# A change to a kernel

A Trainium2 kernel in Tile. Each change is traced through the code before it is run; then its result is given, and at the end why.

## The inputs

From the reference program:

~~~python
D_MODEL = 1024
BATCH = 1
SEQ = 512
DEPTH = 1
D_CONV = D_MODEL // 2
CONV_WIDTH = 31
GROUP_DIM = 64
N_HEADS = 8
N_KV_HEADS = 2
HEAD_DIM = 64
D_ATTN = N_HEADS * HEAD_DIM
D_KV = N_KV_HEADS * HEAD_DIM
WINDOW = 128
BLOCK = 128
D_IN = 2 * D_CONV + D_ATTN + 2 * D_KV
N_GROUPS = 4
EXPERTS_PER_GROUP = 8
N_EXPERTS = N_GROUPS * EXPERTS_PER_GROUP
TOP_K = 2
D_EXPERT = D_MODEL // 4
ALPHA = (2.0 * DEPTH) ** 0.25
BETA = (8.0 * DEPTH) ** -0.25
EPS = 1e-5
NEG_INF = -1e30
kernel_name = "hymba_conformer_swa_sink_hmoe_deepnorm_adaln"
_drawn_inputs = setup_inputs
def setup_inputs(seed: int = 0) -> dict:
    key = jax.random.key(seed)
    ks = jax.random.split(key, 32)
    L, D = DEPTH, D_MODEL
    nrm = lambda k, shp, s: jax.random.normal(k, shp, jnp.float32) * s
    col_scale = jnp.concatenate([
        jnp.full((2 * D_CONV,), BETA), jnp.ones((D_ATTN + D_KV,)), jnp.full((D_KV,), BETA)])
    return {
        "x": nrm(ks[0], (BATCH, SEQ, D), 1.0),
        "c": nrm(ks[1], (BATCH, D), 1.0),
        "w_ada": nrm(ks[2], (L, D, 6 * D), 0.5 * D ** -0.5),
        "b_ada": nrm(ks[3], (L, 6 * D), 0.02),
        "w_in": nrm(ks[4], (L, D, D_IN), D ** -0.5) * col_scale,
        "b_in": nrm(ks[5], (L, D_IN), 0.02),
        "conv_w": nrm(ks[6], (L, CONV_WIDTH, D_CONV), CONV_WIDTH ** -0.5),
        "conv_b": nrm(ks[7], (L, D_CONV), 0.02),
        "conv_ln_g": 1.0 + nrm(ks[8], (L, D_CONV), 0.02),
        "conv_ln_b": nrm(ks[9], (L, D_CONV), 0.02),
        "conv_out_g": 1.0 + nrm(ks[10], (L, D_CONV), 0.02),
        "sinks": nrm(ks[11], (L, N_HEADS), 0.5),
        "attn_out_g": 1.0 + nrm(ks[12], (L, D_ATTN), 0.02),
        "w_out": nrm(ks[13], (L, D_CONV + D_ATTN, D), (D_CONV + D_ATTN) ** -0.5 * BETA),
        "b_out": nrm(ks[14], (L, D), 0.02),
        "ln1_g": 1.0 + nrm(ks[15], (L, D), 0.02),
        "ln1_b": nrm(ks[16], (L, D), 0.02),
        "w_router_group": nrm(ks[17], (L, D, N_GROUPS), D ** -0.5),
        "b_router_group": nrm(ks[18], (L, N_GROUPS), 0.01),
        "w_router_expert": nrm(ks[19], (L, D, N_EXPERTS), D ** -0.5),
        "b_router_expert": nrm(ks[20], (L, N_EXPERTS), 0.01),
        "w_gate": nrm(ks[21], (L, N_EXPERTS, D, D_EXPERT), D ** -0.5 * BETA),
        "w_up": nrm(ks[22], (L, N_EXPERTS, D, D_EXPERT), D ** -0.5 * BETA),
        "w_down": nrm(ks[23], (L, N_EXPERTS, D_EXPERT, D), D_EXPERT ** -0.5 * BETA),
        "ln2_g": 1.0 + nrm(ks[24], (L, D), 0.02),
        "ln2_b": nrm(ks[25], (L, D), 0.02),
    }
def setup_inputs(seed=0):
    import zlib
    import numpy as np
    out = dict(_drawn_inputs(seed))
    spreads = {}
    factors = {'b_ada': 4.806,
     'b_in': 5.545,
     'conv_b': 7.882,
     'conv_ln_g': 8.0,
     'conv_ln_b': 8.0,
     'conv_out_g': 8.0,
     'sinks': 8.0,
     'attn_out_g': 8.0,
     'b_out': 8.0,
     'ln1_g': 2.848,
     'ln1_b': 2.85,
     'w_router_group': 4.556,
     'b_router_group': 8.0,
     'w_router_expert': 4.519,
     'b_router_expert': 8.0,
     'w_gate': 4.15,
     'w_up': 3.991,
     'w_down': 4.012,
     'ln2_g': 2.859,
     'ln2_b': 2.806}
    for name, (base, spread) in spreads.items():
        noise = np.random.default_rng([zlib.crc32(name.encode()), seed]).standard_normal(out[name].shape)
        drawn = base * np.exp(spread * noise) if base else spread * noise
        out[name] = __import__('jax').numpy.asarray(drawn.astype(out[name].dtype))
    for name, factor in factors.items():
        out[name] = (out[name] * factor).astype(out[name].dtype)
    return out
~~~

## The kernel

This version passes the check below. Parts that the changes do not touch are left out, as marked.

~~~python
from contextlib import ExitStack
import concourse.bass as bass
import concourse.tile as tile
from concourse import mybir
from concourse.masks import make_identity
from concourse._compat import with_exitstack
F32 = mybir.dt.float32
F32R = mybir.dt.float32r
BF = mybir.dt.bfloat16
F16 = mybir.dt.float16
I32 = mybir.dt.int32
U32 = mybir.dt.uint32
AF = mybir.ActivationFunctionType
ALU = mybir.AluOpType
ET = mybir.EngineType
AX = mybir.AxisListType
P = 128
SEQ = 512
D = 1024
NB = 4
KD = 8
NE = 32
FE = 256
DC = 512
TAPS = 31
ALPHA = 2.0 ** 0.25
# ... lines 27 to 30 left out
def hymba_block(ctx, tc, x, c, w_ada, b_ada, w_in, b_in, conv_w, conv_b, conv_ln_g, conv_ln_b,
                conv_out_g, sinks, attn_out_g, w_out, b_out, ln1_g, ln1_b, w_rg, b_rg, w_re, b_re,
                w_gate, w_up, w_down, ln2_g, ln2_b, out, dbg=None):
    nc = tc.nc
    x, out = x[0], out[0]
    w_ada, b_ada, w_in, w_out = w_ada[0], b_ada[0], w_in[0], w_out[0]
    w_gate, w_up, w_down = w_gate[0], w_up[0], w_down[0]
    dbg = dbg or {}
    def pool(name, bufs=1, **kw):
# ... lines 40 to 46 stand in the diff
    mid = ExitStack()
    pm_ = mid.enter_context(tc.tile_pool(name="mid", bufs=1))
    p1 = ExitStack()
    ph = p1.enter_context(tc.tile_pool(name="ph", bufs=1, side="right"))
    pc1 = p1.enter_context(tc.tile_pool(name="cst1", bufs=1, side="right"))
    inp = ExitStack()
    pi = inp.enter_context(tc.tile_pool(name="inp", bufs=1, side="right"))
    def psA(name):
        return ps.tile([P, 512], F32, tag="A", name=name, bufs=4)
    def psB(name):
        return ps.tile([P, 512], F32, tag="B", name=name, bufs=2)
    def pstp(name):
        return ps.tile([P, 512], F32, tag="tp", name=name, bufs=2)
    def w4(name, dt=F32):
        return pr.tile([P, D], dt, tag="w4", name=name, bufs=4)
    def k2(name, dt=F32):
        return ph.tile([P, 512], dt, tag="k2", name=name, bufs=3)
    def bcast(ap, n):
        return bass.AP(tensor=ap.tensor, offset=ap.offset, ap=[[0, n]] + [list(a) for a in ap.ap])
    V, S, G = nc.vector, nc.scalar, nc.gpsimd
    class InOrder:
        def matmul(self, *a, **kw):
            return tc.keep_in_program_order(nc.tensor.matmul(*a, **kw))
        def transpose(self, *a, **kw):
            return tc.keep_in_program_order(nc.tensor.transpose(*a, **kw))
    T = InOrder()
    class Ring:
        def __init__(self, chunks):
            self.ck, self.n, self.todo, self.out, self.end = chunks, len(chunks), [], 0, 0
        def push(self, key, load):
            self.todo.append((key, load))
            self.pump()
        def pump(self):
# ... lines 80 to 86 stand in the diff
            self.end += n
            self.pump()
    ck = {}
    RW, RS = Ring((0, 1, 2)), Ring((4, 5, 6, 3, 7))
# ... lines 91 to 97 stand in the diff
    nrow = [0]
    small_loads = []
    def later_load(dst, src):
        small_loads.append((dst, src))
    def some(n):
        for _ in range(min(n, len(small_loads))):
            nc.sync.dma_start(*small_loads.pop(0))
    def stage_rows(key, src, n):
        r = nrow[0]
        rows[key] = r
        nrow[0] += n
        later_load(stg[r:r + n, :], src)
# ... lines 110 to 115 left out
    for key, src in (("bq", b_in[0, 1024:1536]), ("ag", attn_out_g[0])):
        r = nrow[0]
        rows[key] = r
        nrow[0] += 4
        later_load(stg[r:r + 4, :].rearrange("j (s c) -> j s c", s=2), src.rearrange("(s j c) -> j s c", s=2, j=4))
    cws = k2("cws")[0:TAPS, :]
    later_load(cws, conv_w[0])
    bm = pc1.tile([P, 2, 512], F32, tag="bm", name="bm")
    G.memset(bm, 0.0)
# ... lines 125 to 140 left out
    def load_ada0(i, h):
        def go(t):
            src = w_ada[4 * h * P:4 * (h + 1) * P, 0:2048].rearrange("(kk p) (v q n) -> p kk v q n", kk=4, v=2, q=4)
# ... lines 144 to 149 left out
    def load_in(c0, c1=None):
# ... lines 151 to 160 left out
    def load_quarter(i):
        cs = slice(i * 256, (i + 1) * 256)
# ... lines 163 to 177 left out
    ident = cst.tile([P, P], F32, name="ident")
# ... lines 179 to 187 left out
    gsc = pc1.tile([P, 1], F32, name="gsc")
    V.memset(gsc, 1.0)
    V.memset(gsc[0:64, :], 1.0 / ALPHA)
    on512 = pc1.tile([P, P], F32, name="on512")
    V.memset(on512, 1.0 / DC)
    onesb = pc1.tile([P, P], BF, name="onesb")
    V.memset(onesb, 1.0)
    triu = pc1.tile([P, P], BF, name="triu")
    G.affine_select(out=triu, in_=onesb, pattern=[[1, P]], compare_op=ALU.is_gt, fill=0.0,
                    base=0, channel_multiplier=-1)
    maskf = k2("maskf")[:, 0:256]
    V.memset(maskf, 0.0)
    G.affine_select(out=maskf[:, 0:128], in_=maskf[:, 0:128], pattern=[[1, P]],
                    compare_op=ALU.is_gt, fill=BIGN, base=0, channel_multiplier=-1)
    G.affine_select(out=maskf[:, 128:256], in_=maskf[:, 128:256], pattern=[[-1, P]],
                    compare_op=ALU.is_ge, fill=BIGN, base=0, channel_multiplier=1)
    maskb = pc1.tile([P, 256], BF, name="maskb")
    G.tensor_copy(maskb, maskf)
    iota1 = cst.tile([P, 800], F16, name="iota1")
    G.iota(iota1, pattern=[[1, 800]], base=0, channel_multiplier=0, allow_small_or_imprecise_dtypes=True)
    iota0 = pc1.tile([P, 32], F32, name="iota0")
    G.iota(iota0, pattern=[[1, 32]], base=0, channel_multiplier=0, allow_small_or_imprecise_dtypes=True)
    epst = pc1.tile([P, 1], F32, name="epst")
    V.memset(epst, EPS)
    mhalf = cst.tile([P, 1], F32, name="mhalf")
# ... lines 213 to 219 stand in the diff
    V.tensor_copy(colc, tp[:, 0:24])
    sil = pc1.tile([P, KD], F32, name="sil")
    S.activation(sil, colc[:, 0:KD], AF.Sigmoid)
    V.tensor_mul(sil, sil, colc[:, 0:KD])
    crep = pc1.tile([P, KD, 32], F32, tag="crep", name="crep")
    V.tensor_copy(crep, sil[:, :, None].to_broadcast([P, KD, 32]))
    bsc1 = pc1.tile([P, KD], F32, name="bsc1")
    V.tensor_scalar(bsc1, colc[:, 16:24], 1.0, None, op0=ALU.add)
    col = pc1.tile([P, 64], F32, name="col")
    cw = pc1.tile([P, NB, 32], F32, name="cw")
    def C(key, i=0, n=1):
        r = rows[key] + i
        return col[:, r:r + n]
    def columns():
        tp = pstp("tp_stg")
        T.transpose(tp[:, 0:64], stg, ident[0:64, 0:64])
        V.tensor_copy(col, tp[:, 0:64])
        tp = pstp("tp_cw")
        for g in range(4):
            T.transpose(tp[:, g * 32:g * 32 + TAPS], cws[:, g * P:(g + 1) * P], ident[:TAPS, :TAPS])
        V.tensor_copy(cw[:, :, 0:TAPS], tp[:, :P].rearrange("p (g t) -> p g t", t=32)[:, :, 0:TAPS])
    xT = ph.tile([P, KD, SEQ], F32, tag="b16", name="xT", bufs=1)
    def x_t(k):
        tp = pstp("tp_x")
        for b in range(NB):
            T.transpose(tp[:, b * P:(b + 1) * P], xacc[:, b, k * P:(k + 1) * P], ident)
        (V.tensor_copy if k % 2 else S.copy)(xT[:, k, :], tp)
    def ada0(acc, i, h):
        t = ck["a0", i, h].rearrange("p (kk n) -> p kk n", kk=4)
        for j in range(4):
            T.matmul(acc[j * 32:(j + 1) * 32, :], crep[:, 4 * h + j, :], t[:, j, :], start=h == 0, stop=h == 1,
                     tile_position=(0, j * 32))
# ... lines 252 to 254 left out
    def finish0(acc, i):
        ms = pi.tile([P, 512], F32, tag="ms0", name="ms0")
        V.tensor_copy(ms, acc)
        pc = pstp("pc0")[:, 0:4]
# ... lines 259 to 286 left out
    def split(u, a):
# ... lines 288 to 291 left out
        for i, src in enumerate(srcs):
            cs = slice(i * w, (i + 1) * w)
# ... lines 294 to 299 left out
    def split4(u, i):
        src = units[u][1]()[0][:, 2 * i:2 * i + 2, :]
# ... lines 302 to 342 left out
    held = {}
    def post_ua(g, acc):
        held[g] = acc
    def post_ub(g, acc):
        sg = pm_.tile([P, 512], F32, tag="sg", name="sg", bufs=2)
        S.activation(sg, acc, AF.Sigmoid, bias=C("bu", 4 + g))
# ... lines 349 to 358 left out
        S.activation(kT, acc, AF.Identity, bias=C("bkv", 0))
    def post_v(acc):
        vT = pm_.tile([P, 512], F32, tag="sg", name="vT", bufs=2)
        S.activation(vT, acc, AF.Identity, bias=C("bkv", 1))
        held["v"] = vT
        RW.done()
    def v_t():
        tp = pstp("tp_v")
# ... lines 367 to 464 left out
    T = nc.tensor
# ... lines 466 to 481 left out
    pr0 = rws.enter_context(tc.tile_pool(name="rows0", bufs=1, side="right", reuse_waits="tile"))
    row = {}
    att = ExitStack()
    pa_ = att.enter_context(tc.tile_pool(name="att", bufs=1, reuse_waits="tile"))
    def load_wo(o):
        def go(t):
# ... lines 488 to 490 left out
            else:
                wv = w_out[512:1024, :].rearrange("(s j c) n -> s c j n", s=2, j=4)
# ... lines 493 to 504 left out
        S.activation(rt, rt, AF.Exp, scale=-0.5)
# ... lines 506 to 548 left out
        V.scalar_tensor_tensor(rs, rs, EPS, rs, op0=ALU.mult, op1=ALU.mult)
    def weights_t(b):
        k0 = keys(b)[0]
        ex = st_[b, "ex"]
        for kt in range(k0, 2):
            for s in range(2):
                tp = pstp("tp_p")
# ... lines 556 to 599 left out
    def conv_var():
        pv = pstp("lnv")
# ... lines 602 to 607 left out
    def conv_silu():
        for g in range(4):
            S.activation(y[:, g, :], y[:, g, :], AF.Silu, bias=C("cbb", g), scale=C("cg", g))
    def conv_squares():
        for g in range(4):
            S.activation(vp[:, g, 0:512], y[:, g, :], AF.Square)
# ... lines 614 to 616 left out
    def conv_rms():
        pms = []
        for g in range(4):
            pms.append(psA("rm"))
            T.matmul(pms[g], bd, vp[:, g, 0:512], start=True, stop=True)
        for g in range(4):
            rt = rstd(pms[g], "rtr")
            V.scalar_tensor_tensor(y[:, g, :], y[:, g, :], C("cog", g), rt, op0=ALU.mult, op1=ALU.mult)
# ... lines 625 to 633 stand in the diff
    step(1)
    v_t()
    side = [
        lambda: fill(5, 99),
        lambda: (fill(99, 99), denominators(0)),
        lambda: (conv_sum(y, G), step(2), weights_t(0), conv_mean(), conv_centre()),
        lambda: (conv_squares(), values(0), denominators(1), conv_var()),
        lambda: (weights_t(1), att_rms(0), conv_scale()),
        lambda: (step(99), values(1), conv_silu(), exp_table(), att_out(0)),
    ]
    for t in range(6):
        exponentials(*divmod(t, 2))
        side[t]()
# ... lines 647 to 655 stand in the diff
    rws4 = cst.tile([16, P], F32, name="rws4")
    for i, src in enumerate((flat[1, 1024:2048], ln1_b[0])):
        nc.sync.dma_start(rws4[8 * i:8 * i + 8, :], src.rearrange("(k p) -> k p", p=P))
    sh2 = pc1.tile([P, KD], F32, name="sh2")
    sc2 = pc1.tile([P, KD], F32, name="sc2")
    nc.sync.dma_start(sh2, flat[0, 1024:2048].rearrange("(p k) -> p k", k=KD))
    nc.sync.dma_start(sc2, flat[1, 0:1024].rearrange("(p k) -> p k", k=KD))
    Gc = cst.tile([P, KD], F32, name="Gc")
    Bc = cst.tile([P, KD], F32, name="Bc")
    csb = pc1.tile([P, 40], F32, name="csb")
    V.tensor_scalar(sc2, sc2, 1.0, None, op0=ALU.add)
# ... lines 667 to 669 left out
    def router_rows():
        pl = pstp("tp_rb")
        for i, c_ in enumerate((Bc, Gc)):
            for k in range(KD):
                T.matmul(pl[0:1, i * 40:(i + 1) * 40], c_[:, k:k + 1], wr[:, k, :], start=k == 0, stop=k == KD - 1)
        rw2 = pc1.tile([1, 80], F32, name="rw2")
        V.tensor_scalar(rw2, pl[0:1, 0:80], float(DC), None, op0=ALU.mult)
        return rw2
    def router_bias(rw2):
        pl = pstp("tp_rc")
# ... lines 680 to 682 left out
        V.tensor_mul(wr, wr, Gc[:, :, None].to_broadcast([P, KD, 40]))
# ... lines 684 to 693 left out
    row["bo"] = pc1.tile([P, D], F32, tag="bm", name="rbo")
    nc.sync.dma_start(row["bo"], bcast(b_out[0], P))
    for o in (2, 3, 0, 1):
        t = ck["wo", o].rearrange("p (k n) -> p k n", k=2)
        G.tensor_tensor(t, t, row["g1"][:, None, :].to_broadcast([P, 2, D]), op=ALU.mult)
    G.tensor_tensor(row["bo"], row["bo"], row["g1"], op=ALU.mult)
    for b in range(NB):
        G.tensor_tensor(xacc[:, b, :], xacc[:, b, :], row["bo"], op=ALU.add)
    row["lg"] = pr0.tile([P, D], F32, tag="rw", name="rlg")
    nc.sync.dma_start(row["lg"], bcast(ln1_g[0], P))
# ... lines 704 to 733 stand in the diff
    sx = {}
    def oproj(b, hf, mids={}):
        if hf == 0:
            sx[b, "st"] = small("st", 12)
            sx[b, "xh"] = pr.tile([P, D], F32, name=f"xh{b}")
        po = psA("po")
        for i, k in enumerate([4, 5, 6, 7, 0, 1, 2, 3]):
            if i in mids:
                mids[i]()
            T.matmul(po.rearrange("t (c k) -> t c k", k=4), y[:, k, b * P:(b + 1) * P], wo[k][:, :, 4 * hf:4 * hf + 4],
                     start=i == 0, stop=i == KD - 1)
        xv = sx[b, "xh"].rearrange("t (k p) -> t p k", p=P)[:, :, 4 * hf:4 * hf + 4]
        tv = xacc[:, b, :].rearrange("t (p k) -> t p k", k=KD)[:, :, 4 * hf:4 * hf + 4]
        V.tensor_tensor(xv, po.rearrange("t (c k) -> t c k", k=4), tv, op=ALU.add)
        V.bn_stats(sx[b, "st"][:, hf * 6:(hf + 1) * 6], sx[b, "xh"][:, hf * 512:(hf + 1) * 512])
    def moments(b):
# ... lines 750 to 752 left out
        V.tensor_scalar(ve, mv[:, 1:2], EPS / ALPHA ** 2, None, op0=ALU.add)
        rst = small(f"rst{b}", 1)
        G.tensor_tensor(rst, ve, mhalf, op=ALU.pow)
        nmr = small("nmr", 1)
        V.scalar_tensor_tensor(nmr, mv[:, 0:1], -1.0, rst, op0=ALU.mult, op1=ALU.mult)
        lgb = small(f"lgb{b}", 40)
        V.scalar_tensor_tensor(lgb, csb, nmr, brb, op0=ALU.mult, op1=ALU.add)
        sx[b, "n"] = rst, nmr, lgb
    def normal(b):
        xh = sx[b, "xh"]
        S.activation(xh, xh, AF.Identity, bias=sx[b, "n"][1], scale=sx[b, "n"][0])
        nc.sync.dma_start(xhd[b * P:(b + 1) * P, :], xh)
    def residual1(b):
# ... lines 766 to 771 stand in the diff
            sx[b, "xhT"] = pr.tile([P, KD, P], F32, tag="xhT", name="xhT")
        tp = pstp("tp_h")
        for q in range(4):
            T.transpose(tp[:, q * P:(q + 1) * P], xh[:, (4 * hf + q) * P:(4 * hf + q + 1) * P], ident)
        S.copy(sx[b, "xhT"][:, 4 * hf:4 * hf + 4, :].rearrange("p k t -> p (k t)"), tp)
    def logits(b, ks=range(KD)):
        for k in ks:
            T.matmul(pls[:, b, :], sx[b, "xhT"][:, k, :], wr[:, k, :], start=k == 0, stop=k == KD - 1)
    rt_ = {}
    def choose(bs):
# ... lines 782 to 784 left out
        for i, b in enumerate(bs):
            V.scalar_tensor_tensor(lg[:, i, :], pls[:, b, :], sx[b, "n"][0], sx[b, "n"][2], op0=ALU.mult, op1=ALU.add)
# ... lines 787 to 795 left out
        V.tensor_tensor(om, iota0[:, None, 0:4].to_broadcast([P, n, 4]), gf[:, :, None].to_broadcast([P, n, 4]),
# ... lines 797 to 826 left out
    def first_slots(bs):
# ... lines 828 to 835 left out
        R = R32[:, 2 * b0:2 * (b0 + n), :]
# ... lines 837 to 862 left out
    def tables(b):
        L = pr.tile([P, 2, 32], F32, tag="L", name="L", bufs=2)
# ... lines 865 to 872 left out
    def first_rows(bs):
        n = len(bs)
        cs = slice(2 * bs[0], 2 * (bs[0] + n))
# ... lines 876 to 887 left out
    rtt = pc1.tile([P, D], F32, tag="bm", name="rtt")
    OH = rtt[:, 0:512].rearrange("p (b s) -> p b s", b=NB)
    Eall = rtt[:, 512:768].rearrange("p (c e) -> p c e", e=32)
    R32 = rtt[:, 768:1024].rearrange("p (c e) -> p c e", e=32)
    Ltok = pc1.tile([P, KD, 32], F32, tag="crep", name="Ltok")
    rkall = pr.tile([P, 2 * NB], F32, name="rkall")
    oproj(0, 0)
    att_out(2)
    psm = psB("psm")
    prk = psm[:, 0:128].rearrange("p (b e) -> p b e", b=NB)
    pcn = psm[:, 128:160]
    pls = psm[:, 192:352].rearrange("p (b c) -> p b c", b=NB)
# ... lines 900 to 908 left out
        if b >= 0:
            slots0([b])
            done[b]()
    for b in range(1, NB):
        if b > 1:
# ... lines 914 to 920 stand in the diff
        exps(b - 1)
        oproj(b, 1, {1: lambda: tabs(b - 2), 4: lambda: transposed(b, 0), 6: lambda: (
            rank([b - 1]), first_slots([b - 1]), first_rows([b - 1]), logits(b, range(4)) if b == NB - 1 else None)})
        if b == 1:
            att_rms(3)
            att_out(3)
# ... lines 927 to 936 stand in the diff
    gather0(0, range(4, KD))
# ... lines 938 to 943 stand in the diff
    gather0(2, range(4, KD))
    exps(3)
    S.preload_act_table_set("silu_and_others")
    first_slots([3])
    first_rows([3])
    gates([2])
    gather0(3)
    xt0 = cst.tile([P, KD, P], F32, name="xt0")
    for k in range(KD):
        src = xg0[k // 4][:, (k % 4) * P:(k % 4 + 1) * P]
        if k < 4:
# ... lines 955 to 963 stand in the diff
    gu0 = psA("gu0")
# ... lines 965 to 971 stand in the diff
    tabs(3)
# ... lines 973 to 994 stand in the diff
    V.tensor_scalar(kf, pcn, 32.5, None, op0=ALU.is_gt)
    for lim in (160.5, 288.5, 416.5):
        V.scalar_tensor_tensor(kf, pcn, lim, kf, op0=ALU.is_gt, op1=ALU.add)
    X = cst.tile([P, 5, 8], F32, name="X")
    V.memset(X[:, 0, :], 0.0)
    for j in range(4):
        V.tensor_add(X[:, j + 1, :], X[:, j, :], kf[:, 8 * j:8 * j + 8])
    xe_ = k2("xe")[:, 0:256].rearrange("p (c e) -> p c e", c=8)
    V.tensor_mul(xe_, Eall, X[:, 0:4, :].rearrange("p j q -> p (j q)")[:, None, :].to_broadcast([P, 8, 32]))
    rq = cst.tile([P, 8], F32, name="rq")
    V.tensor_reduce(rq, xe_, axis=AX.X, op=ALU.add)
    V.scalar_tensor_tensor(rq, rkall, 31.5, rq, op0=ALU.is_gt, op1=ALU.mult)
    V.scalar_tensor_tensor(rq, rq, 128.0, rkall, op0=ALU.mult, op1=ALU.add)
    Eq = k2("Eq")[:, 0:64].rearrange("p (c q) -> p c q", c=8)
    V.tensor_reduce(Eq, Eall.rearrange("p c (j q) -> p c q j", j=4), axis=AX.X, op=ALU.add)
    Lq = cst.tile([P, 8, 4, 8], F32R, name="Lq")
    V.tensor_tensor(Lq, Eq[:, :, None, :].to_broadcast([P, 8, 4, 8]),
                    s4.rearrange("p b k a -> p (b k) a")[:, :, :, None].to_broadcast([P, 8, 4, 8]), op=ALU.mult)
# ... lines 1013 to 1074 stand in the diff
    V.tensor_tensor(l3.rearrange("p (g j q) -> p g j q", g=NU, j=3), X[:, None, 1:4, :].to_broadcast([P, NU, 3, 8]),
                    iota1[:, 0:NU, None, None].to_broadcast([P, NU, 3, 8]), op=ALU.is_le)
# ... lines 1077 to 1102 stand in the diff
                              skip_runtime_bounds_check_because="counts of 512 tokens")
    def to_xt(xg, ps_, xt):
        for hf in range(2):
            tp = ps_("tp_g")
            for q in range(4):
# ... lines 1108 to 1114 stand in the diff
                    V.tensor_scalar(xt[:, k, :], tp[:, q * P:(q + 1) * P], Gc[:, k:k + 1], Bc[:, k:k + 1],
                                    op0=ALU.mult, op1=ALU.add)
        return xt
    def unit_xt(xg, ps_):
        return to_xt(xg, ps_, mo.tile([P, D], F32, tag="xtx", name="xtx", bufs=2).rearrange("p (k n) -> p k n", k=KD))
    def scaled(pys, gate, ys=None):
        if ys is None:
            ys = mo.tile([P, D], F32, tag="ys", name="ys", bufs=2)
        for n in range(2):
            fs = slice(n * 512, (n + 1) * 512)
            V.scalar_tensor_tensor(ys[:, fs], pys[n], gate, g2r[:, fs], op0=ALU.mult, op1=ALU.mult)
        return ys
    scatter(0, scaled(py0, gt[:, 0:1]))
    to_xt(xgb, pstp, xt0)
    gather(2, xgb)
    xu = unit_xt(xgx[0], pstp)
    gather(8 + 1, xgx[0])
    ps1.close()
    pe = pool("pe", space=bass.MemoryType.PSUM, reuse_waits="tile")
    def psR(name):
        return pe.tile([P, 512], F32, tag="r", name=name, bufs=7)
    def act(gu):
        a = ab("ab")
        for h in range(2):
            hs = slice(h * P, (h + 1) * P)
            S.activation(a[:, hs], gu[:, h * P:(h + 1) * P], AF.Silu)
            V.tensor_mul(a[:, hs], a[:, hs], gu[:, FE + h * P:FE + (h + 1) * P])
        return a
    def act_t(a, tag):
        at = mo.tile([P, 2, P], F32, tag=tag, name=tag)
        tp = psR("tp_a")
        for k in range(2):
            T.transpose(tp[:, k * P:(k + 1) * P], a[:, k * P:(k + 1) * P], ident)
            V.tensor_copy(at[:, k, :], tp[:, k * P:(k + 1) * P])
        return at
    def lane_of(q, g):
        return value(8 + 8 * g + q, [ET.PE], 3)
# ... lines 1152 to 1158 stand in the diff
        col = 8 + 8 * g + q
# ... lines 1160 to 1180 stand in the diff
                        gather(8 + 8 * g + q, xgx[g % 2])
                        lane = lane_of(q, g)
                        unit_down(q, g, w, lane, unit_up(q, g, w, lane, unit_xt(xgx[g % 2], psR)))
    def base_up(q):
# ... lines 1185 to 1191 stand in the diff
        pys = [psR("py") for n in range(2)]
# ... lines 1193 to 1228 stand in the diff
                to_xt(xgb, psR, xt0)
                if q < 6:
                    gather(q + 2, xgb)
        if q:
            at = act_t(a, "atb")
        if q and not last:
# ... lines 1235 to 1263 stand in the diff
        nfs[0] += n
# ... lines 1265 to 1275 stand in the diff
                     skip_group_check=True)
    total(0)
    for b in range(NB):
        if b < NB - 1:
            total(b + 1)
        st = f_small(12)
        for n in range(2):
            V.bn_stats(st[:, n * 6:(n + 1) * 6], pcs[b][n])
        mv = f_small(2)
        V.bn_aggr(mv, st)
        ve = f_small(1)
# ... lines 1287 to 1293 stand in the diff
        if b < NB - 1:
            for n in range(2):
                fs = slice(n * 512, (n + 1) * 512)
                S.activation(t[:, fs], t[:, fs], AF.Copy, scale=rst)
                f_add(b, n)
        else:
            for n in range(2):
                fs = slice(n * 512, (n + 1) * 512)
                V.scalar_tensor_tensor(t[:, fs], t[:, fs], rst, ln2r[:, 1, fs], op0=ALU.mult, op1=ALU.add)
                nc.sync.dma_start(out[b * P:(b + 1) * P, fs], t[:, fs])
TCK = dict(schedule_with_timeline_sim=True)
NPT = 12
VF = (4,) * 8 + (4, 3) * 5 + (0, 0)
PF = (2, 3) * 8 + (2, 2, 2, 2)
# ... lines 1308 to 1316 stand in the diff
        'b_router_group', 'w_router_expert', 'b_router_expert', 'w_gate', 'w_up', 'w_down', 'ln2_g', 'ln2_b']
_OUTS = [((1, 512, 1024), 'float32')]
def kernel(**inputs):
    import numpy as _np
    import concourse.bacc as _bacc
    from concourse.bass_utils import run_bass_kernel_spmd as _run
    nc = _bacc.Bacc("TRN2", target_bir_lowering=False, num_devices=1)
    arrays, args = {}, []
    for name in _INS:
        a = _np.ascontiguousarray(inputs[name])
        arrays[f"in_{name}_dram"] = a
        args.append(nc.dram_tensor(f"in_{name}_dram", a.shape, mybir.dt.from_np(a.dtype), kind="ExternalInput").ap())
    for i, (shape, dtype) in enumerate(_OUTS):
        dt = mybir.dt.from_np(_np.dtype(dtype))
        args.append(nc.dram_tensor(f"out_{i}_dram", shape, dt, kind="ExternalOutput").ap())
# ... lines 1332 to 1335 left out
~~~

## The check

Each version is built for the chip and then run in the instruction-level simulator with its race detector on. The run must end, and the outputs must be finite and agree with the reference within bounds. A version can fail by a data race, a semaphore race, a deadlock, NaN or inf, wrong values, a read of memory that it has not written, or a refusal by the build. The simulator fills memory that was never written with NaN and refuses most reads of bytes that still belong to an earlier tile. Tile gives a tile its slot at its first write; tiles of one tag take their slots in the order in which the code first writes them, while other ready work may be reordered; a deadlock over slots is found when the kernel is built.

## Change 1, to the kernel above

~~~diff
--- before.py
+++ after.py
@@ -40,7 +40,7 @@
         return ctx.enter_context(tc.tile_pool(name=name, bufs=bufs, **kw))
     cst = pool("cst")
     ringG = pool("ringG")
-    grp = [ringG.tile([P, 4096], F32, name=f"grp{i}") for i in range(4)]
+    grp = [ringG.tile([P, 8192], F32, name=f"grp{i}") for i in range(2)]
     dram = pool("dram", space=bass.MemoryType.DRAM)
     ps1 = ExitStack()
     ps = ps1.enter_context(tc.tile_pool(name="ps", bufs=1, space=bass.MemoryType.PSUM))
@@ -80,7 +80,7 @@
             while self.todo and self.out < self.end + self.n:
                 key, load = self.todo.pop(0)
                 i = self.ck[self.out % self.n]
-                ck[key] = grp[i // 2][:, i % 2 * 2048:(i % 2 + 1) * 2048]
+                ck[key] = grp[i // 4][:, i % 4 * 2048:(i % 4 + 1) * 2048]
                 load(ck[key])
                 self.out += 1
         def done(self, n=1):
@@ -91,7 +91,7 @@
     stc = k2("stc")[0:24, 0:P]
     stg = k2("stg")[0:64, 0:P]
     V.memset(stg, 0.0)
-    xacc = cst.tile([P, NB, D], F32, name="xacc")
+    xacc = pc1.tile([P, NB, D], F32, name="xacc")
     nc.sync.dma_start(stc[0:8, :], c[0].rearrange("(k p) -> k p", p=P))
     nc.sync.dma_start(stc[8:24, :], b_ada[0:2048].rearrange("(k p) -> k p", p=P))
     rows = {}
@@ -213,7 +213,7 @@
     V.memset(mhalf, -0.5)
     s4 = pc1.tile([P, NB, 2, 4], F32, name="s4")
     for k in range(2):
-        G.iota(s4[:, :, k, 0], pattern=[[P, NB]], base=1 + SEQ * k, channel_multiplier=1, allow_small_or_imprecise_dtypes=True)
+        G.iota(s4[:, :, k, 0], pattern=[[P, NB]], base=1, channel_multiplier=1, allow_small_or_imprecise_dtypes=True)
     tp = pstp("tp_stc")
     T.transpose(tp[:, 0:24], stc, ident[0:24, 0:24])
     colc = pc1.tile([P, 24], F32, name="colc")
@@ -625,9 +625,6 @@
     def scores_maxima(t):
         scores(*divmod(t, 2))
         maxima(*divmod(t, 2))
-    Yd = dram.tile([2 * SEQ, D], F32, name="Yd")
-    zt = k2("zt")[:, 0:256]
-    G.memset(zt, 0.0)
     scores_maxima(0)
     exp_table()
     scores_maxima(1)
@@ -647,9 +644,6 @@
         step(2)
         if t < 4:
             scores_maxima(t + 2)
-        if t == 1:
-            for k in range(8):
-                nc.sync.dma_start(Yd[k * P:(k + 1) * P, :].rearrange("p (s n) -> p s n", s=4), zt[:, None, :].to_broadcast([P, 4, 256]))
         if t == 0:
             row["g1"] = pr0.tile([P, D], F32, tag="rw", name="rg1")
             nc.sync.dma_start(row["g1"], bcast(flat[0, 0:1024], P))
@@ -704,30 +698,32 @@
     S.activation(row["lg"], row["lg"], AF.Copy, scale=ALPHA)
     wo = [ck["wo", i // 2][:, (i % 2) * D:(i % 2 + 1) * D].rearrange("p (c k) -> p c k", k=KD) for i in range(KD)]
     pr = rws.enter_context(tc.tile_pool(name="rows", bufs=1, side="right", reuse_waits="tile"))
-    slots = [grp[0], grp[1]]
+    pairs, singles = [grp[0]], []
     W = {}
-    loads = [(q, i) for q in range(8) for i in range(6)]
+    loads = [(0, 0), (0, 1), (0, 2), (1, 0), (0, 3), (1, 2), (1, 3), (1, 1)] + [(q, i) for q in range(2, 8) for i in range(4)]
     nld = [0]
     def load_group(t, q, i, eng=None):
         eng = eng or nc.sync
-        if i < 4:
-            t = t.rearrange("p (j m k f) -> p j m (k f)", j=4, m=2, k=2)
+        if i < 2:
+            t = t.rearrange("p (j m k f) -> p j m (k f)", j=4, m=2, k=4)
             for m, w in enumerate((w_gate, w_up)):
-                eng.dma_start(t[:, :, m], w.rearrange("(j q) (p k) f -> q p j k f", q=8, k=KD)[q, :, :, 2 * i:2 * i + 2, :]
-                              .rearrange("p j k f -> p j (k f)"))
-            return t.rearrange("p j m (k f) -> p j m k f", k=2)
-        t = t.rearrange("p (j n) -> p j n", j=4)
-        wd = w_down.rearrange("(j q) (k p) n -> q k p j n", q=8, p=P)[q, i - 4]
+                wv = w.rearrange("(j q) (p k) f -> q p j k f", q=8, k=KD)[q, :, :, 4 * i:4 * i + 4, :].rearrange("p j k f -> p j (k f)")
+                for h in range(2):
+                    eng.dma_start(t[:, 2 * h:2 * h + 2, m], wv[:, 2 * h:2 * h + 2])
+            return t.rearrange("p j m (k f) -> p j m k f", k=4)
+        t = t[:, 0:4096].rearrange("p (j n) -> p j n", j=4)
+        wd = w_down.rearrange("(j q) (k p) n -> q k p j n", q=8, p=P)[q, i - 2]
         for h in range(2):
             eng.dma_start(t[:, 2 * h:2 * h + 2], wd[:, 2 * h:2 * h + 2])
         return t
     def emit_loads(upto):
         while nld[0] < min(upto, len(loads)):
             q, i = loads[nld[0]]
-            W[q, i] = load_group(slots[nld[0] % NG], q, i)
+            W[q, i] = load_group(pairs[(2 * q + i) % 3] if i < 2 else singles[(2 * q + i - 2) % 4], q, i)
             nld[0] += 1
-    emit_loads(2)
+    emit_loads(1)
     xhd = dram.tile([SEQ, D], F32, name="xhd")
+    accd = dram.tile([SEQ, D], F32, name="accd")
     Aall = pc1.tile([P, NB, 32], BF, name="Aall")
     def small(nm, n, dt=F32):
         return pr.tile([P, n], dt, tag=f"s_{nm}{n}", name=nm, bufs=2 if nm in ("mv", "ve", "nmr", "st", "dd") else 1)
@@ -766,6 +762,8 @@
         tv = xacc[:, b, :].rearrange("t (p k) -> t p k", k=KD)
         G.tensor_tensor(tv, sx[b, "xh"].rearrange("t (k p) -> t p k", p=P),
                         row["lg"].rearrange("t (p k) -> t p k", k=KD), op=ALU.mult)
+        G.tensor_tensor(xacc[:, b, :], xacc[:, b, :], g2r, op=ALU.add)
+        nc.sync.dma_start(accd[b * P:(b + 1) * P, :], xacc[:, b, :])
     def transposed(b, hf):
         xh = sx[b, "xh"]
         if hf == 0:
@@ -914,7 +912,7 @@
             gates([b - 2])
             done[b - 2] = tables(b - 2)
         oproj(b, 0, {3: lambda: (transposed(b - 1, 1), weights_t(3) if b == 1 else None),
-                     6: lambda: (logits(b - 1), normal(b - 1), residual1(b - 1))})
+                     6: lambda: (logits(b - 1), normal(b - 1), residual1(b - 1) if b > 1 else None)})
         if b == 1:
             values(3)
         choose([b - 1])
@@ -927,10 +925,21 @@
             att.close()
             mid.close()
             ringB = pool("ringB", reuse_waits="tile")
-            slots += [ringB.tile([P, 4096], F32, name=f"grpB{i}") for i in range(NGB)]
-            emit_loads(len(slots))
+            pairs.append(ringB.tile([P, 8192], F32, name="grpB"))
+            singles.append(ringB.tile([P, 4096], F32, name="dnB"))
+            g2r = ringB.tile([P, D], F32, name="g2r")
+            nc.sync.dma_start(g2r, bcast(ln1_b[0], P))
+            emit_loads(3)
+            S.activation(g2r, g2r, AF.Copy, scale=ALPHA)
+            residual1(0)
             psl = psA("psl")[:, 0:32]
         moments(b)
+    def spread(pb, r, n):
+        for j in range(4):
+            i = 8 * r + 4 * n + j
+            T.matmul(pb[:, j * P:(j + 1) * P], ident[0:16, i:i + 1].to_broadcast([16, P]), rws4, start=j == 0, stop=j == 3,
+                     skip_group_check=True)
+        return pb
     xg0 = [psA("xg0"), psA("xg1")]
     gather0(0, range(4))
     transposed(3, 1)
@@ -938,6 +947,7 @@
     logits(3, range(4, KD))
     normal(3)
     choose([3])
+    pbs = [spread(pstp("pb"), 0, n) for n in range(2)]
     gather0(1)
     gather0(2, range(4))
     rank([3])
@@ -955,9 +965,11 @@
             V.tensor_scalar(xt0[:, k, :], src, Gc[:, k:k + 1], Bc[:, k:k + 1], op0=ALU.mult, op1=ALU.add)
         else:
             S.activation(xt0[:, k, :], src, AF.Identity, bias=Bc[:, k:k + 1], scale=Gc[:, k:k + 1])
-    slots += grp[2:]
-    emit_loads(len(slots))
+    pairs.append(grp[1])
+    emit_loads(4)
     residual1(3)
+    for n in range(2):
+        S.copy(g2r[:, n * 512:(n + 1) * 512], pbs[n])
     done[2] = tables(2)
     gates([3])
     done[3] = tables(3)
@@ -965,7 +977,7 @@
     def gate_up0(ks):
         for k in ks:
             for j in range(4):
-                T.matmul(gu0[j * 32:(j + 1) * 32, :], xt0[:, k, j * 32:(j + 1) * 32], W[0, k // 2][:, j, :, k % 2, :],
+                T.matmul(gu0[j * 32:(j + 1) * 32, :], xt0[:, k, j * 32:(j + 1) * 32], W[0, k // 4][:, j, :, k % 4, :],
                          start=k == 0, stop=k == KD - 1, tile_position=(0, j * 32))
     gate_up0(range(2))
     tabs(2)
@@ -973,22 +985,17 @@
     for b in range(NB):
         T.matmul(pcn, onesb, Aall[:, b, :], start=b == 0, stop=b == NB - 1, skip_group_check=True)
     gate_up0(range(2, KD))
-    NS = 72
+    NS = 8 + 8 * NU
     tk = cst.tile([P, NS], F32, name="tk")
     gt = cst.tile([P, NS], F32, name="gt")
-    idg = cst.tile([P, NS], I32, name="idg")
-    ids = cst.tile([P, NS], I32, name="ids")
+    idx = cst.tile([P, NS], I32, name="idx")
     ixf = cst.tile([P, NS], F32, name="ixf")
     def index(c0, c1):
         cs = slice(c0, c1)
-        n = c1 - c0
-        ix = ixf[:, 0:n]
+        ix = ixf[:, 0:c1 - c0]
         V.tensor_scalar(ix, tk[:, cs], 0.0, NOSLOT, op0=ALU.is_equal, op1=ALU.mult)
-        V.scalar_tensor_tensor(ix, tk[:, cs], -1.0, ix, op0=ALU.add, op1=ALU.add)
-        V.tensor_copy(ids[:, cs], ix)
-        V.tensor_scalar(tk[:, cs], ix, SEQ - 0.5, -float(SEQ), op0=ALU.is_gt, op1=ALU.mult)
-        V.tensor_add(tk[:, cs], tk[:, cs], ix)
-        V.tensor_copy(idg[:, cs], tk[:, cs])
+        V.scalar_tensor_tensor(tk[:, cs], tk[:, cs], -1.0, ix, op0=ALU.add, op1=ALU.add)
+        V.tensor_copy(idx[:, cs], tk[:, cs])
     V.tensor_copy(tk[:, 0:8], psl[:, 0:8])
     index(0, 8)
     kf = cst.tile([P, 32], F32, name="kf")
@@ -1013,62 +1020,67 @@
     rws.close()
     p1.close()
     ringC = pool("ringC", side="right", reuse_waits="tile")
-    slots += [ringC.tile([P, 4096], F32, name=f"grpC{i}") for i in range(NGC)]
-    assert len(slots) == NG
+    singles += [ringC.tile([P, 4096], F32, name=f"dnC{i}") for i in range(3)]
     mg = pool("mg", side="right", reuse_waits="tile")
     mo = pool("mo", side="right", reuse_waits="tile")
-    emit_loads(NG)
+    emit_loads(7)
     xgb = mg.tile([P, D], F32, name="xgb")
     xgx = [mg.tile([P, D], F32, name=f"xgx{i}") for i in range(2)]
     def gather(col, t):
         G.indirect_dma_start(out=t, out_offset=None, in_=xhd,
-                             in_offset=bass.IndirectOffsetOnAxis(ap=idg[:, col:col + 1], axis=0),
+                             in_offset=bass.IndirectOffsetOnAxis(ap=idx[:, col:col + 1], axis=0),
                              bounds_check=SEQ - 1, oob_is_err=False)
     def scatter(col, t):
-        G.indirect_dma_start(out=Yd, out_offset=bass.IndirectOffsetOnAxis(ap=ids[:, col:col + 1], axis=0),
-                             in_=t, in_offset=None, bounds_check=2 * SEQ - 1, oob_is_err=False)
+        G.indirect_dma_start(out=accd, out_offset=bass.IndirectOffsetOnAxis(ap=idx[:, col:col + 1], axis=0),
+                             in_=t, in_offset=None, bounds_check=SEQ - 1, oob_is_err=False, compute_op=ALU.add)
     G.memset(xgb, 0.0)
     gather(1, xgb)
     for t in xgx:
         G.memset(t, 0.0)
-    g2r = mo.tile([P, D], F32, name="g2r")
-    def spread(pb, r, n):
-        for j in range(4):
-            i = 8 * r + 4 * n + j
-            T.matmul(pb[:, j * P:(j + 1) * P], ident[0:16, i:i + 1].to_broadcast([16, P]), rws4, start=j == 0, stop=j == 3,
-                     skip_group_check=True)
-        return pb
     def ab(name):
         return mo.tile([P, FE], F32, tag="ab", name=name, bufs=3)
-    for n in range(2):
-        S.copy(g2r[:, n * 512:(n + 1) * 512], spread(pstp("pb"), 0, n))
-    a0 = ab("a0")
-    S.activation(a0, gu0[:, 0:FE], AF.Silu)
-    V.tensor_mul(a0, a0, gu0[:, FE:2 * FE])
-    at0 = mo.tile([P, 2, P], F32, tag="atb", name="at0")
-    tp = pstp("tp_a0")
-    for k in range(2):
-        T.transpose(tp[:, k * P:(k + 1) * P], a0[:, k * P:(k + 1) * P], ident)
-        V.tensor_copy(at0[:, k, :], tp[:, k * P:(k + 1) * P])
-    V.tensor_copy(gt[:, 0:8], psl[:, 8:16])
     py0 = [psA("py0") for n in range(2)]
-    for n in range(2):
-        for k in range(2):
-            for j in range(4):
-                T.matmul(py0[n][j * 32:(j + 1) * 32, :], at0[:, k, j * 32:(j + 1) * 32],
-                         W[0, 4 + k][:, j, n * 512:(n + 1) * 512], start=k == 0, stop=k == 1, tile_position=(0, j * 32))
-    ptab = psB("ptab")
+    ptab, ptab2 = psB("ptab"), psA("ptab2")
     def unit_table(c):
         R = mo.tile([P, D], F32, tag="ys", name="R", bufs=2).bitcast(F32R)[:, 0:768]
         V.tensor_scalar(R, iota1[:, 32:800], rq[:, c:c + 1], None, op0=ALU.is_equal)
         L = Lq[:, c].rearrange("p a q -> p (a q)")
         T.matmul(ptab[0:32, :], L, R[:, 0:512], start=c == 0, stop=c == 7, skip_group_check=True)
-        T.matmul(ptab[32:64, 0:256], L.bitcast(F32), R[:, 512:768].bitcast(F32), start=c == 0, stop=c == 7,
-                 tile_position=(0, 32), skip_group_check=True)
-    for c in range(8):
+        T.matmul(ptab2[0:32, 0:256], L, R[:, 512:768], start=c == 0, stop=c == 7, skip_group_check=True)
+    for c in range(4):
         unit_table(c)
+    a0 = ab("a0")
+    S.activation(a0, gu0[:, 0:FE], AF.Silu)
+    V.tensor_mul(a0, a0, gu0[:, FE:2 * FE])
+    for c in range(4, 8):
+        unit_table(c)
+    tab = mo.tile([P, D], F32, tag="xtx", name="tab", bufs=2)[0:32, 0:768]
+    V.tensor_copy(tab[:, 0:512], ptab[0:32, :])
+    S.copy(tab[:, 512:768], ptab2[0:32, 0:256])
+    psx = pstp("tp_sx")[:, 0:192]
+    for g in range(NU):
+        T.transpose(psx[:, g * 32:(g + 1) * 32], tab[:, g * P:(g + 1) * P], ident[0:32, 0:32])
+    at0 = mo.tile([P, 2, P], F32, tag="atb", name="at0")
+    tp = pstp("tp_a0")
+    for k in range(2):
+        T.transpose(tp[:, k * P:(k + 1) * P], a0[:, k * P:(k + 1) * P], ident)
+    px = psx.rearrange("p (g a q) -> p g a q", a=4, q=8)
+    V.tensor_copy(tk[:, 8:NS].rearrange("p (g q) -> p g q", q=8), px[:, :, 0, :])
+    index(8, NS)
+    for g in range(2):
+        gather(8 + 8 * g, xgx[g])
+    V.tensor_copy(at0, tp[:, 0:2 * P].rearrange("p (k n) -> p k n", k=2))
+    gv = gt[:, 8:NS].rearrange("p (g q) -> p g q", q=8)
+    V.tensor_copy(gv, px[:, :, 1, :])
+    V.tensor_add(gv, gv, px[:, :, 2, :])
+    V.tensor_copy(gt[:, 0:8], psl[:, 8:16])
+    for n in range(2):
+        for k in range(2):
+            for j in range(4):
+                T.matmul(py0[n][j * 32:(j + 1) * 32, :], at0[:, k, j * 32:(j + 1) * 32],
+                         W[0, 2 + k][:, j, n * 512:(n + 1) * 512], start=k == 0, stop=k == 1, tile_position=(0, j * 32))
     cnt = cst.tile([P, 57], I32, name="cnt")
-    lf = mo.tile([P, D], F32, tag="xtx", name="lf", bufs=2)
+    lf = ab("lf")
     V.tensor_copy(lf[:, 0:8], X[:, 4, :])
     V.tensor_reduce(lf[:, 56:57], X[:, 4, :], axis=AX.X, op=ALU.max)
     l3 = lf[:, 64:64 + 144]
@@ -1077,26 +1089,6 @@
     V.tensor_reduce(lf[:, 8:56].rearrange("p (g q) -> p g q", q=8), l3.rearrange("p (g j q) -> p g q j", g=NU, j=3),
                     axis=AX.X, op=ALU.add)
     V.tensor_copy(cnt, lf[:, 0:57])
-    tab = mo.tile([P, D], F32, tag="xtx", name="tab", bufs=2)[0:64, 0:512]
-    V.tensor_copy(tab[:, 0:256], ptab[0:64, 0:256])
-    S.copy(tab[0:32, 256:512], ptab[0:32, 256:512])
-    psx = pstp("tp_sx")
-    for g in range(4):
-        n = 64 if g < 2 else 32
-        T.transpose(psx[:, g * 64:g * 64 + n], tab[0:n, g * P:(g + 1) * P], ident[0:n, 0:n])
-    V.memset(tk[:, 56:72], 0.0)
-    pv_ = psx[:, 0:256].rearrange("p (g h a q) -> p h g a q", h=2, a=4, q=8)
-    for h, n in ((0, 4), (1, 2)):
-        cs = slice(8 + 32 * h, 8 + 32 * h + 8 * n)
-        V.tensor_copy(tk[:, cs].rearrange("p (g q) -> p g q", q=8), pv_[:, h, 0:n, 0, :])
-    index(8, NS)
-    for h, n in ((0, 4), (1, 2)):
-        cs = slice(8 + 32 * h, 8 + 32 * h + 8 * n)
-        gv = gt[:, cs].rearrange("p (g q) -> p g q", q=8)
-        V.tensor_copy(gv, pv_[:, h, 0:n, 1, :])
-        V.tensor_add(gv, gv, pv_[:, h, 0:n, 2, :])
-    for g in range(2):
-        gather(8 + 8 * g, xgx[g])
     ENG = [ET.PE, ET.Activation, ET.DVE, ET.Pool]
     def value(c, engines, most):
         return nc.values_load(cnt[0:1, c:c + 1], min_val=0, max_val=most, engines=engines,
@@ -1108,7 +1100,7 @@
                 T.transpose(tp[:, q * P:(q + 1) * P], xg[:, (4 * hf + q) * P:(4 * hf + q + 1) * P], ident)
             for q in range(4):
                 k = 4 * hf + q
-                if q % 2:
+                if hf:
                     S.activation(xt[:, k, :], tp[:, q * P:(q + 1) * P], AF.Identity, bias=Bc[:, k:k + 1],
                                  scale=Gc[:, k:k + 1])
                 else:
@@ -1152,7 +1144,7 @@
     def unit_up(q, g, w, lane, xt):
         gu = psR("gu")
         for k in range(KD):
-            T.matmul(gu, xt[:, k, :], w(q, k // 2)[:, bass.ds(lane, 1), :, k % 2, :].rearrange("p o m f -> p (o m) f"),
+            T.matmul(gu, xt[:, k, :], w(q, k // 4)[:, bass.ds(lane, 1), :, k % 4, :].rearrange("p o m f -> p (o m) f"),
                      start=k == 0, stop=k == KD - 1)
         return act(gu)
     def unit_down(q, g, w, lane, a):
@@ -1160,21 +1152,18 @@
         at = act_t(a, "at")
         pys = [psR("py") for n in range(2)]
         for k in range(2):
-            wk = w(q, 4 + k)[:, bass.ds(lane, 1), :].rearrange("p o n -> p (o n)")
+            wk = w(q, 2 + k)[:, bass.ds(lane, 1), :].rearrange("p o n -> p (o n)")
             for n in range(2):
                 T.matmul(pys[n], at[:, k, :], wk[:, n * 512:(n + 1) * 512], start=k == 0, stop=k == 1)
         scatter(col, scaled(pys, gt[:, col:col + 1]))
     def rest():
-        nw = [0]
         def w(q, i):
             if (q, i) not in got:
-                t = slots[(len(loads) - 6 + nw[0] % 2) % NG]
-                nw[0] += 1
-                got[q, i] = load_group(t, q, i, S)
+                got[q, i] = load_group(pairs[1] if i < 2 else singles[i - 2], q, i, G)
             return got[q, i]
-        with tc.If(value(56, ENG + [ET.SP], NU) > 2):
+        with tc.If(value(56, ENG, NU) > 2):
             for q in range(8):
-                n = value(q, ENG + [ET.SP], NU)
+                n = value(q, ENG, NU)
                 for g in range(2, NU):
                     got = {}
                     with tc.If(n > g):
@@ -1185,7 +1174,7 @@
         gu = pe.tile([P, 512], F32, name="gub")
         for k in range(KD):
             for j in range(4):
-                T.matmul(gu[j * 32:(j + 1) * 32, :], xt0[:, k, j * 32:(j + 1) * 32], W[q, k // 2][:, j, :, k % 2, :],
+                T.matmul(gu[j * 32:(j + 1) * 32, :], xt0[:, k, j * 32:(j + 1) * 32], W[q, k // 4][:, j, :, k % 4, :],
                          start=k == 0, stop=k == KD - 1, tile_position=(0, j * 32))
         return act(gu)
     def base_down(q, at):
@@ -1193,36 +1182,33 @@
         for k, n in ((0, 0), (0, 1), (1, 0), (1, 1)):
             for j in range(4):
                 T.matmul(pys[n][j * 32:(j + 1) * 32, :], at[:, k, j * 32:(j + 1) * 32],
-                         W[q, 4 + k][:, j, n * 512:(n + 1) * 512], start=k == 0, stop=k == 1,
+                         W[q, 2 + k][:, j, n * 512:(n + 1) * 512], start=k == 0, stop=k == 1,
                          tile_position=(0, j * 32))
         return pys
-    def gathered(b):
-        for k in range(2):
-            V.tensor_add(xacc[:, b, :], xacc[:, b, :], yv[k][:, b, :])
     def residual(b, n):
         pc = psR("pc")
-        T.matmul(pc, ident, xacc[:, b, n * 512:(n + 1) * 512], start=True, stop=False, skip_group_check=True)
+        T.matmul(pc, ident, accv[:, b, n * 512:(n + 1) * 512], start=True, stop=False, skip_group_check=True)
         return pc
-    def shift1():
-        for n in range(2):
-            pb = spread(psR("pb"), 1, n)
-            for b in range(NB):
-                xv = xacc[:, b, n * 512:(n + 1) * 512]
-                V.scalar_tensor_tensor(xv, pb, ALPHA, xv, op0=ALU.mult, op1=ALU.add)
-    ln2r = slots[(len(loads) + 2) % NG][:, 0:2 * D].rearrange("p (i n) -> p i n", i=2)
     got_w = lambda q, i: W[q, i]
+    def downs(q, u):
+        with tc.If(nq > 0):
+            unit_down(q, 0, got_w, lane[0], u[0])
+            with tc.If(nq > 1):
+                unit_down(q, 1, got_w, lane[1], u[1])
     for q in range(8):
         last = q == 7
-        n = value(q, ENG, NU)
+        if last:
+            rest()
+        nq = value(q, ENG, NU)
         lane = [lane_of(q, g) for g in range(2)]
         if q:
             a = base_up(q)
         u = {}
-        with tc.If(n > 0):
+        with tc.If(nq > 0):
             u[0] = unit_up(q, 0, got_w, lane[0], xu)
-            with tc.If(n > 1):
+            with tc.If(nq > 1):
                 u[1] = unit_up(q, 1, got_w, lane[1], unit_xt(xgx[1], psR))
-        emit_loads(NG + 6 * q + 4)
+        emit_loads(4 * q + 9)
         if not last:
             gather(8 + 8 + q + 1, xgx[1])
             if q:
@@ -1235,29 +1221,25 @@
             xu = unit_xt(xgx[0], psR)
             if q < 6:
                 gather(8 + q + 2, xgx[0])
+        if last:
+            downs(q, u)
+            accv = singles[0].rearrange("p (b n) -> p b n", b=NB)
+            ln2r = singles[1][:, 0:2 * D].rearrange("p (i n) -> p i n", i=2)
+            for b in range(NB):
+                nc.sync.dma_start(accv[:, b, :], accd[b * P:(b + 1) * P, :])
+            for i, src in enumerate((ln2_g[0], ln2_b[0])):
+                nc.sync.dma_start(ln2r[:, i, :], bcast(src, P))
         if q:
             ys = scaled(base_down(q, at), gt[:, q:q + 1], xt0.rearrange("p k n -> p (k n)") if last else None)
-            if not last:
+        if not last:
+            if q:
                 scatter(q, ys)
-        with tc.If(n > 0):
-            unit_down(q, 0, got_w, lane[0], u[0])
-            with tc.If(n > 1):
-                unit_down(q, 1, got_w, lane[1], u[1])
-        emit_loads(NG + 6 * q + 6)
+            downs(q, u)
         if q == 0:
             xu = unit_xt(xgx[0], psR)
             gather(8 + 2, xgx[0])
-        if q == 3:
-            shift1()
     oh = xgb[:, 0:SEQ]
     V.tensor_scalar(oh, iota1[:, 0:SEQ], tk[:, 7:8], None, op0=ALU.is_equal)
-    rest()
-    yv = [slots[(len(loads) + k) % NG].rearrange("p (b n) -> p b n", b=NB) for k in range(2)]
-    for b in range(NB):
-        for k in range(2):
-            nc.sync.dma_start(yv[k][:, b, :], Yd[k * SEQ + b * P:k * SEQ + (b + 1) * P, :])
-    for i, src in enumerate((ln2_g[0], ln2_b[0])):
-        nc.sync.dma_start(ln2r[:, i, :], bcast(src, P))
     fsm = ab("fsm")
     nfs = [0]
     def f_small(n):
@@ -1265,11 +1247,10 @@
         return fsm[:, nfs[0] - n:nfs[0]]
     def f_add(b, n):
         fs = slice(n * 512, (n + 1) * 512)
-        G.tensor_tensor(xacc[:, b, fs], xacc[:, b, fs], ln2r[:, 1, fs], op=ALU.add)
-        nc.sync.dma_start(out[b * P:(b + 1) * P, fs], xacc[:, b, fs])
+        G.tensor_tensor(accv[:, b, fs], accv[:, b, fs], ln2r[:, 1, fs], op=ALU.add)
+        nc.sync.dma_start(out[b * P:(b + 1) * P, fs], accv[:, b, fs])
     pcs = {}
     def total(b):
-        gathered(b)
         pcs[b] = [residual(b, n) for n in range(2)]
         for n in range(2):
             T.matmul(pcs[b][n], oh[:, b * P:(b + 1) * P], ys[:, n * 512:(n + 1) * 512], start=False, stop=True,
@@ -1287,7 +1268,7 @@
         V.tensor_scalar(ve, mv[:, 1:2], EPS, None, op0=ALU.add)
         rst = f_small(1)
         G.tensor_tensor(rst, ve, mhalf, op=ALU.pow)
-        t = xacc[:, b, :]
+        t = accv[:, b, :]
         for n in range(2):
             fs = slice(n * 512, (n + 1) * 512)
             V.scalar_tensor_tensor(t[:, fs], pcs[b][n], mv[:, 0:1], ln2r[:, 0, fs], op0=ALU.subtract, op1=ALU.mult)
@@ -1308,9 +1289,6 @@
 WARM = (512, 256, 512)
 UB = 3
 UM = 0
-NGB = 3
-NGC = 2
-NG = 4 + NGB + NGC
 NU = 6
 _INS = ['x', 'c', 'w_ada', 'b_ada', 'w_in', 'b_in', 'conv_w', 'conv_b', 'conv_ln_g', 'conv_ln_b',
         'conv_out_g', 'sinks', 'attn_out_g', 'w_out', 'b_out', 'ln1_g', 'ln1_b', 'w_router_group',
~~~

### Trace

1. Inventory, in diff order.
- `grp` becomes 2 tiles of 8192 instead of 4 of 4096, and Ring uses `i // 4`.
- `xacc` moves from `cst` to `pc1`. `s4` has base 1 for both k. `Yd` and `zt` are removed.
- The loader uses `pairs` (8192, gate and up) and `singles` (4096, down), with 4 loads per q.
- `accd` (DRAM) is added. `residual1` adds `g2r` and stores the row block. `g2r` moves to `ringB`.
- `spread` is issued earlier, holding two `tp` tiles.
- `NS` goes from 72 to 56, and one `idx` replaces `idg` and `ids`. `scatter` accumulates into `accd`.
- The unit tables go into `ptab` and `ptab2`. `lf` goes to tag `ab`.
- `rest()` moves ahead of q = 7, loading on G. The tail reads `accd` into `singles[0]` and `ln2` into `singles[1]`.

2. Ring chunks. Chunks 0..3 were `grp[0]`, `grp[1]`; they are now `grp[0]`. The early load used exactly those chunks while `wo` was live, and `emit_loads(1)` still touches only those. Chunks 4..7 wait for `pairs.append(grp[1])`, after the last `oproj`. The set of bytes overwritten early is not enlarged.

3. Is any slot index missing when a load is emitted?
- (0,0) goes to pairs[0]. After ringB, (0,1) goes to pairs[1] and (0,2) to singles[0].
- `emit_loads(4)` sends (1,0) to pairs[2], appended one line above.
- `emit_loads(7)` sends (0,3), (1,2), (1,3) to singles 1, 2, 3, and `singles` has four entries by then.

4. Is a weight overwritten before its last reader in code order?
- q=0, `emit_loads(9)`: (1,1) to pairs[3%3=0] over W[0,0], (2,0) to pairs[1] over W[0,1]. Both follow the q=0 gate and up matmuls.
- q=1, up to 13: (2,1) to pairs[2] over W[1,0], (2,2) and (2,3) to singles 0 and 1 over W[0,2], W[0,3], whose readers `py0` and `downs(0)` precede. (3,0) to pairs[0] over W[1,1], after its matmuls.
- q=6, limit 33 capped at 32: (7,1) to pairs[0] over W[6,0], (7,2) and (7,3) to singles 2 and 3 over the q=5 downs.
Every overwrite follows its readers, and Tile adds the waits.

5. Load shapes. 4·2·4·256 = 8192 fills a pair, and 4·1024 = 4096 fills a single. Destination `t[:, 2h:2h+2, m]` is [128, 2, 1024]; the source `p j (k f)` slice agrees. The matmuls use `k // 4`, `k % 4` and `W[q, 2 + k]`, which is consistent.

6. `rest()` before q = 7: does its weight load destroy W[7]? It writes pairs[1] and singles[0], [1]. W[7,0] is in pairs[14%3=2], W[7,1] in pairs[0], W[7,2] and W[7,3] in singles 2 and 3. What it overwrites is (6,1), (6,2), (6,3), all finished. The DMAs are plain copies, legal on the Pool queue, and ENG includes Pool.

7. Does `rest()` destroy gathered rows? At q=6, `gather(8 + 8 + q + 1, xgx[1])` fetches column 23 for q=7's second unit, read only later by `unit_xt(xgx[1], psR)`. In between, `gather(8 + 8 * g + q, xgx[g % 2])` with g=3 or 5 writes xgx[1]. If that branch runs and q=7 has two units, its second unit computes from the wrong rows. It needs some q with more than three units: normally four experts of one q each above 32 tokens. The average load is 512·2/32 = 32, so around half the experts exceed it and four together is uncommon. g=2 writes xgx[0], whose q=7 content is already in `xu`. This is a data-dependent wrong value, not certain on these inputs.

8. Does live `xu` block `rest()`? Tag `xtx` has two slots. `xu` holds one, and units inside use the other in turn; slots come from a free pool. `unit_xt(xgx[1])` beside a live `xu` already has the same demand. No cycle follows.

9. `residual1` and `g2r`. `g2r` gets `ln1_b` times ALPHA at b=1; `residual1(0)` follows there, and 1 and 2 come from later `oproj` calls. `residual1(3)` precedes `S.copy(g2r..., pbs[n])`. The old `shift1` added ALPHA·ln1_b in natural column order, which the broadcast also has. All four blocks of `accd` are written, so no scatter meets unwritten rows.

10. Accumulating scatter. The Trainium skill requires unique indices within one DMA, and a wait between accumulates on the same bytes. A base tile holds four experts of one q, one per group. The mask `om` from `gf` gives each token one group, so its two experts have different q. Extra units are one expert each. Across DMAs the common DRAM tile `accd` makes Tile serialise them. They are issued from G, where accumulate is legal. Out-of-range indices drop under `bounds_check=SEQ - 1`.

11. Index values. With base 1 for both k, `tk` becomes the token, or NOSLOT - 1 for an empty slot, so `idx` serves both directions. `oh` compares `tk[:, 7:8]` with 0..511, which still selects the token. Columns 8..55 are all written, so dropping the old memset exposes nothing.

12. PSUM slots.
- Tag A at the tables: `psl`, `gu0`, `ptab2` are first written, then `py0[0]`; `py0[1]` takes the slot freed by `a0` or the `ptab2` copy, both earlier in code. No cycle.
- Tag tp: `psx` and `tp_a0` fill two slots and neither needs a third.
- `pbs` holds both tp slots from after `choose([3])` to the copy. `gather0` targets `xg0` and rank has `prk`; the bodies of `exps`, `gates`, `first_slots` and `first_rows` are partly left out, so no fault is shown.

13. Tables. Six transposes of [32,128] fill 192 columns in (g a q) order, matching columns 8+8g+q. `ptab2` at partition 0 needs no tile position. `lf` uses columns up to 208 of 256.

14. Space. After `p1.close`, the old xacc 16 + ringB 48 + ringC 32 + g2r 4 = 100 KiB equals the new ringB 52 + ringC 48. While `p1` is open there is 4 KiB more from `g2r`; the total cannot be formed.

15. Tail. `accd` is read after `downs(7)`, into singles[0], whose readers W[6,2] and `rest` are done. `ys` of q=7 enters through `oh`. All scatters precede the read in code, and the tile dependency makes it wait.

16. Weighing. The one concrete fault is xgx[1] under a rarely taken branch (F if met). The unseen tp users are a lesser deadlock risk. The riskiest new access on the ordinary path is the accumulate into `accd`, closed by unique tokens and serialised scatters. A pass is forecast.

Verdict before the run: it passes the check (chance of passing: 72 in 100).

### Result

The version deadlocked.

~~~text
DeadlockException: Deadlock detected!
Tile xtx_4017 (needed by I-4003, BassTileConditionalBlock from kernel.py::1164) is waiting for a slot of tag 'xtx' (without tag= or offset=, a tile's tag is its name) of pool 'mo' (bufs=2); only 1 of that tag's slots is held (by xtx_3916), but this control-flow block can't start until as many are free as its body uses.
If the tiles on a line above must be live at the same time, raise bufs= for their tag or give some of them another tag.
  line 1310, in kernel: with tile.TileContext(nc, **TCK) as tc:
~~~

## Trying a fix

The message names tag 'xtx' of pool 'mo' with bufs=2: xtx_3916 holds one slot, and the block from line 1164 cannot start. Counted from the printed hunk, line 1164 is `with tc.If(value(56, ENG, NU) > 2):` in `rest()`. Its units call `unit_xt` repeatedly, so its body uses both slots. The change moved `rest()` before q=7, while `xu`, made at q=6, awaits q=7's `unit_up`, which follows the block: a cycle. Step 8 dismissed it by treating the block as able to start with one slot. The repair here is to leave no `xtx` tile live across `rest()`. Producing `xu` afterwards costs no space, unlike bufs=3. It must also refetch: `rest()` writes both `xgx` tiles, so columns 15 and 23 are gathered after it, which cures step 7's overwrite too.

~~~diff
--- before.py
+++ after.py
@@ -1200,4 +1200,7 @@
         if last:
             rest()
+            for g in range(2):
+                gather(8 + 8 * g + q, xgx[g])
+            xu = unit_xt(xgx[0], psR)
         nq = value(q, ENG, NU)
         lane = [lane_of(q, g) for g in range(2)]
@@ -1211,5 +1214,6 @@
         emit_loads(4 * q + 9)
         if not last:
-            gather(8 + 8 + q + 1, xgx[1])
+            if q < 6:
+                gather(8 + 8 + q + 1, xgx[1])
             if q:
                 to_xt(xgb, psR, xt0)
@@ -1218,7 +1222,7 @@
         if q:
             at = act_t(a, "atb")
-        if q and not last:
+        if 0 < q < 6:
             xu = unit_xt(xgx[0], psR)
-            if q < 6:
+            if q < 5:
                 gather(8 + q + 2, xgx[0])
         if last:
~~~

When `rest()` starts, the last `xtx` readers are q=6's units, already earlier in code, so both slots can come free. Tags `ab`, `ys`, `at` and `r` likewise hold nothing across it. The gathers and `xu` then follow `rest()`, and q=7 needs one more slot for its second unit. No tile grows, so space is unchanged. The remaining risk is a fault hidden behind the deadlock, such as the accumulates into `accd` or loads from G inside the conditional block. Chance of passing: 80 in 100.

The patched version passed the check.

The pass confirms that the cycle is gone; the patched version was not run on a chip. The patch cures the fault and gives up the early fetch of the unit rows and the early transposes of `xu` for q = 7, which now follow `rest()`. The try sets bufs=3 aside only for its space. By the count below, the 32 `xtx` tiles in the block of `rest()` would use all three slots too, so a live `xu` would still block it; no run tested this. No run tested the refetch of `xgx[1]` alone, nor shows that step 7's branch was taken.

## Why change 1 failed

The rule comes from the message: a control-flow block "can't start until as many are free as its body uses". The body of `rest()` calls `unit_xt` once per q and g, 32 times, so its use reaches the bound of the tag. Before the change `rest()` stood after the loop, when no `xu` had a reader left, and both slots could come free.

On a chip. The build stops while the instructions are being ordered, so no program exists and nothing reaches a chip.

The trace in hindsight. Step 8 went wrong. It asked the right question, then assumed that "units inside use the other in turn". It also claimed that "`unit_xt(xgx[1])` beside a live `xu` already has the same demand". That block contains one `xtx` tile, so one held plus one needed makes two, which fits. Counting `xtx` tiles per outermost `tc.If`, together with Tile scheduling everything inside an `If` as one unit, pointed to the cycle before the run.

Step 7 found a second fault, which no run isolated: the rows fetched for the second unit of q = 7 can be overwritten. Its condition was too narrow: `kf` also counts loads above 160.5, 288.5 and 416.5, so fewer than four experts can give n > 3. Nor was it "uncommon" by the trace's own figure: with half the experts above 32 tokens, taken as independent, four together is 1 in 16 for one q and about 40 in 100 for some q of eight. The "rarely taken branch" of step 16 was not supported either. The patched version lacks this fault, because both `xgx` tiles are gathered again after `rest()`.

To carry over. When a conditional block moves, or a tile comes to be live where one starts, count the tiles of that tag in the whole outermost block, up to `bufs`, and add those made before it that cannot be freed until it has started. If the block does not use those earlier tiles, as `rest()` does not use `xu`, the sum must not exceed `bufs`.
